# Third branch-B attention unit moved from the PE/ACT probability transpose to the VectorE block transpose, with the unit schedule shifted

A Trainium2 kernel in raw Bass, reviewed for correctness before it was run.

## The reference

~~~python
import jax, jax.numpy as jnp
from jax import lax
import numpy as np
D_MODEL = 2048
BATCH = 1
SEQ = 256
DEPTH = 2
HEAD_DIM = 128
ROT_DIM = HEAD_DIM // 4
ROPE_THETA = 500000.0
NORM_EPS = 1e-6
DIL_GROUPS = ((128, 1), (512, 4), (2048, 16))
A_SLOTS = D_MODEL // 512
A_HEADS = A_SLOTS * len(DIL_GROUPS)
A_WIDTH = A_SLOTS * HEAD_DIM
B_Q_HEADS = D_MODEL // 256
B_KV_HEADS = B_Q_HEADS // 4
B_HALF_WINDOW = 128
B_WIDTH = B_Q_HEADS * HEAD_DIM
C_HEADS = D_MODEL // 256
C_DK = 128
C_DV = 128
C_WIDTH = C_HEADS * C_DV
C_CHUNK = 64
N_BRANCHES = 3
SPLIT_SIZES = (
    3 * A_HEADS * HEAD_DIM,
    A_WIDTH,
    B_Q_HEADS * HEAD_DIM,
    B_KV_HEADS * HEAD_DIM,
    B_KV_HEADS * HEAD_DIM,
    B_WIDTH,
    C_HEADS * C_DK,
    C_HEADS * C_DK,
    C_HEADS * C_DK,
    C_HEADS * C_DV,
    C_WIDTH,
    N_BRANCHES * D_MODEL,
)
IN_COLS = sum(SPLIT_SIZES)
kernel_name = "hybrid_dilated_window_hgrn2_encoder"
def rms_norm(t, gain):
    t32 = t.astype(jnp.float32)
    y = t32 * lax.rsqrt(jnp.mean(t32 * t32, axis=-1, keepdims=True) + NORM_EPS)
    return (y * gain.astype(jnp.float32)).astype(t.dtype)
def rope_tables(seq):
    pos = jnp.arange(seq, dtype=jnp.float32)
    inv_freq = ROPE_THETA ** (-jnp.arange(0, ROT_DIM, 2, dtype=jnp.float32) / ROT_DIM)
    ang = pos[:, None] * inv_freq[None, :]
    return jnp.cos(ang), jnp.sin(ang)
def apply_partial_rope(t, cos, sin):
    half = ROT_DIM // 2
    t32 = t.astype(jnp.float32)
    x1, x2, rest = t32[..., :half], t32[..., half:ROT_DIM], t32[..., ROT_DIM:]
    c, s = cos[:, None, :], sin[:, None, :]
    return jnp.concatenate([x1 * c - x2 * s, x2 * c + x1 * s, rest], axis=-1).astype(t.dtype)
def banded_window_attention(q, k, v, half_window, sink=None):
    bsz, L, hq, dh = q.shape
    hkv = k.shape[2]
    grp = hq // hkv
    blk = half_window
    nb = -(-L // blk)
    lp = nb * blk
    pad = lp - L
    q = jnp.pad(q, ((0, 0), (0, pad), (0, 0), (0, 0)))
    kpad = ((0, 0), (blk, pad + blk), (0, 0), (0, 0))
    k = jnp.pad(k, kpad)
    v = jnp.pad(v, kpad)
    def three_blocks(t):
        t = t.reshape(bsz, nb + 2, blk, hkv, dh)
        return jnp.concatenate([t[:, :-2], t[:, 1:-1], t[:, 2:]], axis=2)
    kb, vb = three_blocks(k), three_blocks(v)
    qb = q.reshape(bsz, nb, blk, hkv, grp, dh)
    s = jnp.einsum('bnqhgd,bnkhd->bnhgqk', qb, kb,
                   preferred_element_type=jnp.float32) * (dh ** -0.5)
    qpos = jnp.arange(lp).reshape(nb, blk)
    kpos = (jnp.arange(nb)[:, None] - 1) * blk + jnp.arange(3 * blk)[None, :]
    rel = kpos[:, None, :] - qpos[:, :, None]
    valid = (jnp.abs(rel) <= half_window) & (kpos[:, None, :] >= 0) & (kpos[:, None, :] < L)
    s = jnp.where(valid[None, :, None, None], s, -jnp.inf)
    m = jnp.max(s, axis=-1, keepdims=True)
    if sink is not None:
        sink_b = sink.astype(jnp.float32).reshape(1, 1, hkv, grp, 1, 1)
        m = jnp.maximum(m, sink_b)
    p = jnp.exp(s - m)
    denom = jnp.sum(p, axis=-1, keepdims=True)
    if sink is not None:
        denom = denom + jnp.exp(sink_b - m)
    o = jnp.einsum('bnhgqk,bnkhd->bnqhgd', p / denom, vb.astype(jnp.float32))
    lse = (m + jnp.log(denom))[..., 0].transpose(0, 1, 4, 2, 3)
    o = o.reshape(bsz, lp, hq, dh)[:, :L]
    lse = lse.reshape(bsz, lp, hq)[:, :L]
    return o, lse
def dilated_attention(q, k, v):
    bsz, s, _, dh = q.shape
    outs, lses = [], []
    for g, (window, dil) in enumerate(DIL_GROUPS):
        hs = slice(g * A_SLOTS, (g + 1) * A_SLOTS)
        def gather(t):
            t = t[:, :, hs].reshape(bsz, s // dil, dil, A_SLOTS, dh)
            return t.transpose(0, 2, 1, 3, 4).reshape(bsz * dil, s // dil, A_SLOTS, dh)
        o, lse = banded_window_attention(gather(q), gather(k), gather(v), window // (2 * dil))
        o = o.reshape(bsz, dil, s // dil, A_SLOTS, dh).transpose(0, 2, 1, 3, 4).reshape(bsz, s, A_SLOTS, dh)
        lse = lse.reshape(bsz, dil, s // dil, A_SLOTS).transpose(0, 2, 1, 3).reshape(bsz, s, A_SLOTS)
        outs.append(o)
        lses.append(lse)
    w = jax.nn.softmax(jnp.stack(lses), axis=0)
    out = jnp.einsum('gbsh,gbshd->bshd', w, jnp.stack(outs))
    return out.reshape(bsz, s, A_WIDTH)
def gla_chunk_scan(q, k, log_f, v):
    bsz, s, h, dk = q.shape
    dv = v.shape[-1]
    n = s // C_CHUNK
    def to_chunks(t):
        return t.reshape(bsz, n, C_CHUNK, h, t.shape[-1]).transpose(1, 0, 3, 2, 4)
    causal = jnp.tril(jnp.ones((C_CHUNK, C_CHUNK), dtype=bool))[:, :, None]
    def step(state, inp):
        qx, kx, lfx, vx = inp
        b = jnp.cumsum(lfx, axis=2)
        rel = b[:, :, :, None, :] - b[:, :, None, :, :]
        decay = jnp.exp(jnp.where(causal, rel, -jnp.inf))
        scores = jnp.einsum('bhtk,bhsk,bhtsk->bhts', qx, kx, decay)
        o = (jnp.einsum('bhts,bhsv->bhtv', scores, vx)
             + jnp.einsum('bhtk,bhkv->bhtv', qx * jnp.exp(b), state))
        b_last = b[:, :, -1:, :]
        state = (state * jnp.exp(b_last)[:, :, 0, :, None]
                 + jnp.einsum('bhsk,bhsv->bhkv', kx * jnp.exp(b_last - b), vx))
        return state, o
    state0 = jnp.zeros((bsz, h, dk, dv), jnp.float32)
    _, o = lax.scan(step, state0, (to_chunks(q), to_chunks(k), to_chunks(log_f), to_chunks(v)))
    return o.transpose(1, 0, 3, 2, 4).reshape(bsz, s, h, dv)
def hgrn2_bidirectional(q, f_fwd, f_bwd, inp, gate, lb, norm_gain):
    bsz, s, _ = q.shape
    def heads(t, d):
        return t.reshape(bsz, s, C_HEADS, d).astype(jnp.float32)
    qh = jax.nn.silu(heads(q, C_DK))
    vh = heads(inp, C_DV)
    lb = lb.reshape(C_HEADS, C_DK)
    log_lb = jnp.log(lb)
    def gates(fz):
        fz = heads(fz, C_DK)
        log_f = jnp.logaddexp(log_lb, jnp.log1p(-lb) + jax.nn.log_sigmoid(fz))
        k = (1.0 - lb) * jax.nn.sigmoid(-fz)
        return log_f, k
    lf_f, k_f = gates(f_fwd)
    lf_b, k_b = gates(f_bwd)
    o_f = gla_chunk_scan(qh, k_f, lf_f, vh)
    flip = lambda t: jnp.flip(t, axis=1)
    o_b = flip(gla_chunk_scan(flip(qh), flip(k_b), flip(lf_b), flip(vh)))
    o = o_f + o_b
    o = o * lax.rsqrt(jnp.mean(o * o, axis=-1, keepdims=True) + NORM_EPS)
    o = o * norm_gain.astype(jnp.float32).reshape(C_HEADS, C_DV)
    return o.reshape(bsz, s, C_WIDTH) * jax.nn.silu(gate.astype(jnp.float32))
def setup_inputs(seed: int = 0) -> dict:
    key = jax.random.key(seed)
    ks = jax.random.split(key, 12)
    f32 = jnp.float32
    def dense(k, shape, fan_in):
        return jax.random.normal(k, shape, f32) * (fan_in ** -0.5)
    return {
        "x": jax.random.normal(ks[0], (BATCH, SEQ, D_MODEL), f32),
        "pre_norm": 1.0 + 0.05 * jax.random.normal(ks[1], (DEPTH, D_MODEL), f32),
        "post_norm": 1.0 + 0.05 * jax.random.normal(ks[2], (DEPTH, D_MODEL), f32),
        "w_in": dense(ks[3], (DEPTH, D_MODEL, IN_COLS), D_MODEL),
        "sink_logits": 0.5 * jax.random.normal(ks[4], (DEPTH, B_Q_HEADS), f32),
        "hgrn_lower_bounds": 0.5 * jax.random.normal(ks[5], (DEPTH, C_HEADS * C_DK), f32),
        "hgrn_norm": 1.0 + 0.05 * jax.random.normal(ks[6], (DEPTH, C_WIDTH), f32),
        "w_branch_a": dense(ks[7], (DEPTH, A_WIDTH, D_MODEL), A_WIDTH),
        "w_branch_b": dense(ks[8], (DEPTH, B_WIDTH, D_MODEL), B_WIDTH),
        "w_branch_c": dense(ks[9], (DEPTH, C_WIDTH, D_MODEL), C_WIDTH),
        "w_out": dense(ks[10], (DEPTH, D_MODEL, D_MODEL), D_MODEL),
    }
def reference(x, pre_norm, post_norm, w_in, sink_logits, hgrn_lower_bounds, hgrn_norm,
              w_branch_a, w_branch_b, w_branch_c, w_out):
    bsz, s, _ = x.shape
    cos, sin = rope_tables(s)
    lb_all = jnp.cumsum(jax.nn.softmax(hgrn_lower_bounds.astype(jnp.float32), axis=0), axis=0)
    lb_all = lb_all - lb_all[0:1]
    split_points = [int(p) for p in np.cumsum(SPLIT_SIZES)[:-1]]
    for layer in range(DEPTH):
        xn = rms_norm(x, pre_norm[layer])
        proj = xn @ w_in[layer]
        (a_qkv, a_gate, b_q, b_k, b_v, b_gate,
         c_q, c_ff, c_fb, c_i, c_gate, merge) = jnp.split(proj, split_points, axis=-1)
        a_qkv = a_qkv.reshape(bsz, s, 3, A_HEADS, HEAD_DIM)
        qa = apply_partial_rope(a_qkv[:, :, 0], cos, sin)
        ka = apply_partial_rope(a_qkv[:, :, 1], cos, sin)
        ya = dilated_attention(qa, ka, a_qkv[:, :, 2]) * jax.nn.silu(a_gate.astype(jnp.float32))
        qb = apply_partial_rope(b_q.reshape(bsz, s, B_Q_HEADS, HEAD_DIM), cos, sin)
        kb = apply_partial_rope(b_k.reshape(bsz, s, B_KV_HEADS, HEAD_DIM), cos, sin)
        vb = b_v.reshape(bsz, s, B_KV_HEADS, HEAD_DIM)
        ob, _ = banded_window_attention(qb, kb, vb, B_HALF_WINDOW, sink=sink_logits[layer])
        yb = ob.reshape(bsz, s, B_WIDTH) * jax.nn.silu(b_gate.astype(jnp.float32))
        yc = hgrn2_bidirectional(c_q, c_ff, c_fb, c_i, c_gate, lb_all[layer], hgrn_norm[layer])
        g = jax.nn.sigmoid(merge.astype(jnp.float32)).reshape(bsz, s, N_BRANCHES, D_MODEL)
        dt = x.dtype
        y = (g[:, :, 0] * (ya.astype(dt) @ w_branch_a[layer])
             + g[:, :, 1] * (yb.astype(dt) @ w_branch_b[layer])
             + g[:, :, 2] * (yc.astype(dt) @ w_branch_c[layer]))
        out = y.astype(dt) @ w_out[layer]
        x = x + rms_norm(out, post_norm[layer])
    return x
_drawn_inputs = setup_inputs
def setup_inputs(seed=0):
    import zlib
    import numpy as np
    out = dict(_drawn_inputs(seed))
    spreads = {}
    factors = {'sink_logits': 8.0}
    for name, (base, spread) in spreads.items():
        noise = np.random.default_rng([zlib.crc32(name.encode()), seed]).standard_normal(out[name].shape)
        drawn = base * np.exp(spread * noise) if base else spread * noise
        out[name] = __import__('jax').numpy.asarray(drawn.astype(out[name].dtype))
    for name, factor in factors.items():
        out[name] = (out[name] * factor).astype(out[name].dtype)
    return out
~~~

## The kernel before

This version passed the check below.

Parts that the change does not touch are left out, as marked.

~~~python
from collections import namedtuple
from contextlib import ExitStack
import numpy as np
import concourse.bass as bass
from concourse import mybir
ALU = mybir.AluOpType
ACT = mybir.ActivationFunctionType
AX = mybir.AxisListType
F32 = mybir.dt.float32
F32R = mybir.dt.float32r
BF16 = mybir.dt.bfloat16
U8 = mybir.dt.uint8
P = 128
D = 2048
T = 256
MT = T // P
DEPTH = 2
KT = D // P
CW = 512
QK = 4
TILE = QK * CW
EPS = 1e-6
HD = 128
ROT = HD // 4
HALF = ROT // 2
THETA = 500000.0
SCALE = float(HD) ** -0.5
NEG = -1e30
GROUPS = ((128, 1), (512, 4), (2048, 16))
NG = len(GROUPS)
assert GROUPS[0][1] == 1 and all(dil % MT == 0 for _, dil in GROUPS[1:])
A_COLS = T + (NG - 1) * P
MASK_COLS = A_COLS + T
SLOTS = D // 512
BQ = D // 256
BKV = BQ // 4
BWIN = 128
CH = D // 256
LEVELS = 8
TINY = 1e-18
LN_TINY = float(-np.log(TINY))
CHUNKS = [("rope_qa", g, KT) for g in range(NG)] + [("rope_ka", g, KT) for g in range(NG)]
CHUNKS += [("v_a", g, KT) for g in range(NG)] + [("gate_a", 0, KT)]
CHUNKS += [("gate_b", 0, KT), ("gate_b", 1, KT), ("rope_qb", 0, KT), ("rope_qb", 1, KT), ("rope_kv", 0, KT)]
for _g in range(2):
    CHUNKS += [(k, _g, KT) for k in ("c_q", "c_zf", "c_zb", "c_v", "gate_c")]
for _b, _k in (("a", SLOTS), ("b", BQ), ("c", CH)):
    for _j in range(4):
        CHUNKS += [("merge_" + _b, _j, KT), ("z_" + _b, _j, _k)]
CHUNKS += [("out", j, KT) for j in range(4)]
STEP_OF = []
STEPS = []
for _c, (_kind, _i, _k) in enumerate(CHUNKS):
    STEP_OF.append(len(STEPS))
    STEPS += [(_c, q) for q in range(_k // QK)]
NSTEPS = len(STEPS)
OUT0 = len(CHUNKS) - 4
STEPS[STEP_OF[OUT0]:STEP_OF[OUT0 + 2]] = [(OUT0 + i, q) for i in range(2) for q in range(3)] + [(OUT0, 3), (OUT0 + 1, 3)]
ENDS = {_s: _c for _s, (_c, _q) in enumerate(STEPS) if _q == CHUNKS[_c][2] // QK - 1}
def end_of(kind, i):
    c = [n for n, x in enumerate(CHUNKS) if x[:2] == (kind, i)][0]
    return STEP_OF[c] + CHUNKS[c][2] // QK - 1
TURNED = [c for c, x in enumerate(CHUNKS) if x[0].startswith("rope") or x[0] in ("c_q", "c_zf", "c_zb")]
ROPED = [c for c in TURNED if CHUNKS[c][0].startswith("rope")]
MERGES = [c for c, x in enumerate(CHUNKS) if x[0].startswith("merge")]
A_UNITS = SLOTS * MT
B_UNITS = BKV * MT
UNITS = [end_of("v_a", NG - 1) + 2 + 2 * u for u in range(A_UNITS)]
UNITS += [end_of("rope_kv", 0) + 5 + 2 * u for u in range(B_UNITS)]
TURN_A = UNITS[A_UNITS - 1] + 9
TURN_B = [UNITS[-1] + 6, UNITS[-1] + 8]
REC = [TURN_B[1] + 2 + 15 * u for u in range(4)]
FIRST_LEVEL = 7
Z_A_END = end_of("z_a", 3)
TURN_C = [Z_A_END + 1, Z_A_END + 3, REC[3] + 5, REC[3] + FIRST_LEVEL + 11]
LANDING = 4
ROUNDED = 3
assert NSTEPS % LANDING == 0
SP_EXTRA = TURN_C[3] + 3 + LANDING
assert TURN_C[3] + 2 < end_of("z_c", 0) and SP_EXTRA + 6 < STEP_OF[CHUNKS.index(("out", 0, KT))]
APART_AT = 6
MASKS_AT = 7
PART_AT = [10, 12, 14, 16]
TOTAL = DEPTH * NSTEPS
assert STEP_OF[1] == LANDING and NSTEPS - STEP_OF[OUT0 + 3] == LANDING
X_TILES = [(0, 0), (1, 0), (0, 1), (1, 1), (2, 0), (2, 1), (3, 0), (3, 1)]
X_LAST = [(p, m) for m in range(MT) for p in range(4)]
WARM = 11
SILUS = [c for c, x in enumerate(CHUNKS) if x[0].startswith("gate") or x[0] == "c_q"]
SPLIT = 1280
PIECE = D // 4
PARAMS = KT + CH + BQ + DEPTH * CH + 1
def build(nc, W, X, X_TURNED, CONST, MASKS, LMASKS, PAR, POST, OUT):
    out_v = OUT.rearrange("b (m p) d -> p (b m) d", p=P)
    x_v = X.rearrange("b (m p) d -> p (b m) d", p=P)
    with ExitStack() as ctx:
        def sb(name, shape, dt=F32):
            return ctx.enter_context(nc.sbuf_tensor(name, shape, dt))
        def sem(name):
            return ctx.enter_context(nc.semaphore(name))
        K1 = 1024
        base = (nc.sbuf_base + 31) // 32 * 32
        place = (base + K1 - 1) // K1 * K1
        sb("arena_fence", [P, (place - base + 76 * K1) // 4])
        arena = nc.alloc_sbuf_tensor_at("arena", [P, 76 * K1 // 4], F32, offset=place)
        w_place = nc.sbuf_base
        assert w_place == place + 76 * K1
        sb("weights_fence", [P, LANDING * TILE])
# ... lines 109 to 132 left out
        def piece(at, shape, dt=F32):
            n = int(np.prod(shape))
            v = arena[:, at * K1 // 4: at * K1 // 4 + n]
            if len(shape) == 2:
                return v.rearrange("p (a b) -> p a b", b=shape[1])
            if len(shape) == 3:
                return v.rearrange("p (a b c) -> p a b c", b=shape[1], c=shape[2])
            return v
# ... lines 141 to 153 left out
        PI = piece(40, [2, 512])
        RX = piece(44, [2, 512])
        EQ = piece(48, [4, 512])
# ... lines 157 to 196 left out
        acc = [ctx.enter_context(nc.psum_tensor(f"acc{i}", [P, MT * CW], F32)) for i in range(2)]
        side = [ctx.enter_context(nc.psum_tensor(f"side{i}", [P, MT * CW], F32)) for i in range(2)]
# ... lines 199 to 218 left out
        names = """acc_free0 acc_free1 x_landed
            x_squared x_rstd_ready sorter_ready rstd_sorted apart_ready x_turned xT_hi_ready xT_ready
            staged roped turned tanhed scored masked probs probs_turned probs_copied attended
            normed branch_turned branch_hi branch_lo lb_ready rec_prep rec_exp logs_ready mixed grams
            decays scanned kept rec_out rec_squared rec_rstd_ready rec_y gated summed out_half out_squared out_summed
# ... lines 224 to 236 left out
        for j in range(4):
            turns.append((end_of("z_c", j) + 2, y[:, :, j * CW:(j + 1) * CW], 4, yT_hi[:, 4 * j:4 * j + 4, :],
                          yT_lo[:, 4 * j:4 * j + 4, :], None,
                          flat(y_turned)))
        TURN_AT = {t[0]: n for n, t in enumerate(turns)}
        def split_at(s):
            return TURN_AT.get(s - 2)
        def lhs(c, k):
            kind = CHUNKS[c][0]
            if kind == "out":
                return yT_hi[:, k, :], yT_lo[:, k, :]
            if kind == "z_a" or (kind == "z_c" and k < 4):
                return aT_hi[:, k, :], aT_lo[:, k, :]
            if kind == "z_b":
                return bT_hi[:, k, :], bT_lo[:, k, :]
            if kind == "z_c":
                return cT_hi[:, k - 4, :], cT_lo[:, k - 4, :]
            if kind in ("gate_a", "v_a"):
                return xP_hi[:, k, :], xP_lo[:, k, :]
            return xT_hi[:, k, :], xT_lo[:, k, :]
        def halves(v, level):
            w = v.rearrange("p (n two l) -> p n two l", two=2, l=1 << level)
            return w[:, :, 0, :], w[:, :, 1, :]
        def apart(v):
            return v.rearrange("p (t m) -> p m t", m=MT)
        def unit(u):
            if u < A_UNITS:
                h, m = divmod(u, MT)
                q = [apart(qaT[:, g * SLOTS + h, :])[:, m] for g in range(NG)]
                k = [apart(kaT[:, g * SLOTS + h, :]) for g in range(NG)]
                return q, [k[0]] + [v[:, m] for v in k[1:]], m
            kv, m = divmod(u - A_UNITS, MT)
            q = [qbT[:, 4 * kv + i, m * P:(m + 1) * P] for i in range(4)]
            return q, [kbT[:, kv, :]] * 4, m
        def key_tiles(u):
            if u < A_UNITS:
                return [(t * P, 0, t) for t in range(MT)] + [(T + (g - 1) * P, g, u % MT) for g in range(1, NG)]
            return [(257 * i + t * P, i, t) for i in range(4) for t in range(MT)]
        LAST = len(UNITS) - 1
        def attended_at(u):
            return UNITS[u] + (5 if u < A_UNITS or u == LAST else 3)
        def rec_views(u):
            g, j = u // 2, 2 * (u % 2)
            flat = lambda v: v[:, j:j + 2, :].rearrange("p h t -> p (h t)")
            return flat(cq[g]), cz_both[g][:, :, j * T:(j + 2) * T], cv[g], gate_c[g], 4 * g + j, j
        def keys(l):
            return EQ[:, 1 + (l + 1) % 2]
        def crossed(v, first, apart_by, level, step=1):
            w = v.rearrange("p a b -> p (a b)") if len(v.shape) == 3 else v
            n, length = 512 >> (level + 1), 1 << level
            at = w[:, first:first + 1]
            return bass.AP(at.tensor, at.offset, [at.ap[0], [apart_by, 2], [2 * length, n], [step, length]])
        def parted(dst, src, i):
            cols = slice(4 * i, 4 * i + 4)
            return (dst[:, cols, :].rearrange("p k (m t) -> p k m t", m=MT),
                    src[:, cols, :].rearrange("p k (t m) -> p k m t", m=MT).bitcast(F32))
        def tile_of(v, tile):
            p, m = tile
            return v[:, m, p * PIECE:(p + 1) * PIECE]
        def x_bank(n):
            return side[n % 4 // 2][:, n % 2 * 512:n % 2 * 512 + 512]
        def turn_x(pe, S, n):
            p, m = X_TILES[n]
            if n >= 4:
                pe.wait_ge(S.xT_ready, 4 * (n - 3))
            for i in range(4):
                k = 4 * p + i
                ins = pe.transpose(x_bank(n)[:, i * P:(i + 1) * P], x_sb[:, m, k * P:(k + 1) * P], ident)
            ins.then_inc(S.x_turned, 1)
        def split_x_hi(act, S, n):
            p, m = X_TILES[n]
            act.wait_ge(S.x_turned, n + 1)
            for i in range(4):
                k = 4 * p + i
                act.activation(xT_hi[:, k, m * P:(m + 1) * P], x_bank(n)[:, i * P:(i + 1) * P], ACT.Copy,
                               scale=pre_gain[:, k:k + 1]).then_inc(S.xT_hi_ready, 1)
        def split_x_lo(dve, S, n):
            p, m = X_TILES[n]
            cols = slice(m * P, (m + 1) * P)
# ... lines 316 to 344 left out
        DVE_COLS, POOL_COLS = slice(0, SPLIT), slice(SPLIT, TILE)
        def evacuated(eng, S, c):
            if c in TURNED:
                eng.wait_ge(S.staged, TURNED.index(c) + 1)
            else:
                eng.wait_ge((S.acc_free0, S.acc_free1)[c % 2], len([x for x in range(c % 2, c + 1, 2) if x not in TURNED]))
        with nc.Block() as block:
            @block.sync
            def _(sp):
# ... lines 354 to 375 left out
                for layer in range(DEPTH):
                    S = of_layer[layer]
# ... lines 378 to 410 left out
            def _(pool):
# ... lines 412 to 425 left out
                for layer in range(DEPTH):
                    S = of_layer[layer]
# ... lines 428 to 469 left out
            def _(act):
# ... lines 471 to 491 left out
                for layer in range(DEPTH):
                    S = of_layer[layer]
# ... lines 494 to 532 left out
                    for s in range(3, NSTEPS):
# ... lines 534 to 546 left out
                        if c is not None:
# ... lines 548 to 570 left out
                                    if layer:
                                        act.wait_ge(x_stored, 128 * layer)
                                if kind == "gate_c":
                                    act.wait_ge(S.branch_turned, 1)
                                scaled(dst, accv[acc_of(layer, c)], ACT.Tanh, half_rstd_apart if kind == "gate_a" else half_rstd, S.tanhed)
                            elif kind.startswith("merge"):
                                n = MERGES.index(c)
                                if n == 0:
                                    act.wait_ge(S.turned, len(TURNED))
                                elif n <= 4:
                                    act.wait_ge(S.gated, n)
                                else:
                                    act.wait_ge(S.summed, n - 4)
                                scaled(stage, accv[acc_of(layer, c)], ACT.Tanh, half_rstd, (S.acc_free0, S.acc_free1)[c % 2])
                            elif kind == "out":
                                act.wait_ge(S.summed, 8)
                                if i:
                                    act.wait_ge(S.out_squared, 2 * i)
                                for m in range(MT):
                                    out_square(layer, i, m)
                        c = ENDS.get(s - 5)
                        if c is not None and CHUNKS[c][0] == "c_q":
                            act.wait_ge(S.turned, TURNED.index(c) + 1)
                            act.activation(q_tanh, cq[CHUNKS[c][1]], ACT.Tanh, scale=0.5).then_inc(S.tanhed, 1)
                        for u, s0 in enumerate(UNITS):
                            if s == s0 + 2:
                                act.wait_ge(S.masked, u + 1)
                                b = u % 2
                                if u < A_UNITS:
                                    act.activation(scores_a[b], scores_a[b], ACT.Exp, bias=nmax[:, b, 0:1],
                                                   scale=SCALE, accum_out=dens[:, b, 0:1]).then_inc(S.probs, 1)
                                else:
                                    for i in range(4):
                                        v = scores[:, 257 * i:257 * i + 257]
                                        ins = act.activation(v, v, ACT.Exp, bias=nmax[:, b, i:i + 1], scale=SCALE,
                                                             accum_out=dens[:, b, i:i + 1])
                                        if i == 3:
                                            ins.then_inc(S.probs, 1)
                            if s == s0 + 3 and A_UNITS <= u < LAST:
                                act.wait_ge(S.probs_turned, u - A_UNITS + 1)
                                act.wait_ge(S.attended, u)
                                n = P * len(key_tiles(u))
                                act.activation(probsT[:, 0:n], side[1][:, 0:n], ACT.Copy).then_inc(S.probs_copied, 1)
                        n = split_at(s)
                        if n is not None:
                            _, _, blocks, dst, _, gain, ps = turns[n]
                            act.wait_ge(S.branch_turned, n + 1)
                            src = ps.rearrange("p (i t) -> p i t", t=T)
                            if n == 0:
                                for m in range(MT):
                                    ins = act.activation(dst.rearrange("p i (t m) -> p i m t", m=MT)[:, :, m],
                                                         src[:, :, m * P:(m + 1) * P], ACT.Copy, scale=0.5)
                                ins.then_inc(S.branch_hi, 1)
                            elif gain is None:
                                act.activation(dst, src, ACT.Copy, scale=0.5).then_inc(S.branch_hi, 1)
                            else:
                                for i in range(blocks):
                                    ins = act.activation(dst[:, i], src[:, i], ACT.Copy, scale=gain[:, i:i + 1])
                                ins.then_inc(S.branch_hi, 1)
                        for u in range(4):
                            d = s - REC[u]
                            head = rec_views(u)[4]
                            if d == 1:
                                if u == 0:
                                    act.wait_ge(S.branch_turned, 3)
                                else:
                                    act.wait_ge(S.grams, (LEVELS + 1) * u)
                                act.wait_ge(S.turned, TURNED.index(CHUNKS.index(("c_zb", u // 2, KT))) + 1)
                                act.activation(EQ[:, 0:2], rec_views(u)[1], ACT.Abs).then_inc(S.rec_exp, 1)
                                act.wait_ge(S.rec_exp, 5 * u + 1)
                                act.activation(EQ[:, 0:2], EQ[:, 0:2], ACT.Exp, scale=-1.0).then_inc(S.rec_exp, 1)
                                act.wait_ge(S.rec_exp, 5 * u + 2)
                                act.activation(EQ[:, 2:4], EQ[:, 0:2], ACT.Ln, bias=1.0).then_inc(S.rec_exp, 1)
                            if d == 3:
                                act.wait_ge(S.rec_prep, 2 * u + 1)
                                act.activation(EQ[:, 2:4], PI, ACT.Exp)
                                act.activation(EQ[:, 0:2], RX, ACT.Exp, scale=-1.0).then_inc(S.rec_exp, 1)
# ... lines 648 to 682 left out
            def _(dve):
# ... lines 684 to 695 left out
                def out_chunk(layer, i):
                    S = of_layer[layer]
# ... lines 698 to 705 left out
                def renew(layer, tile):
                    S, (p, m) = of_layer[layer], tile
                    dve.wait_ge(S.out_rstd, m + 1)
                    if p < 3 or m == 1 or layer + 1 < DEPTH:
                        evacuated(dve, S, OUT0 + p)
                    dve.scalar_tensor_tensor(out=tile_of(x_sb, tile), in0=tile_of(y, tile), scalar=rstd[:, m:m + 1],
# ... lines 712 to 743 left out
                def turn_probs(b, blocks):
# ... lines 745 to 749 left out
                    return ins
                def turn_last_probs(blocks):
                    by_head = lambda v: v.rearrange("p (i k) -> p i k", i=4)[:, :, 0:T].rearrange("p i (t k) -> p i t k", k=P)
                    by_tile = lambda v: v.rearrange("p (i t q) -> p i t q", i=4, q=P)
# ... lines 754 to 769 left out
                for layer in range(DEPTH):
                    S = of_layer[layer]
# ... lines 772 to 790 left out
                    else:
                        B = of_layer[layer - 1]
# ... lines 793 to 812 left out
                    for s in range(3, NSTEPS):
# ... lines 814 to 862 left out
                                    ins = dve.scalar_tensor_tensor(out=PI[:, :, cols], in0=z[:, :, cols],
                                                                   scalar=lb_tiny[:, head + h:head + h + 1],
                                                                   in1=EQ[:, 2:4, cols], op0=ALU.mult, op1=ALU.add)
                                ins.then_inc(S.logs_ready, 1)
                            l = d - FIRST_LEVEL
                            if 0 <= l < LEVELS:
                                dve.wait_ge(S.grams, nine + l + 1)
                                src = side[0][:, (nine + l) % 2 * 512:(nine + l) % 2 * 512 + 512].rearrange(
                                    "p (b t) -> p b t", t=P)
                                if l == 0:
                                    if u:
                                        dve.wait_ge(S.rec_out, u)
                                    ins = dve.tensor_copy(S_diag, src)
                                else:
                                    dve.wait_ge(S.kept, nine + l)
                                    ins = dve.copy_predicated(S_diag, lmasks[:, l - 1:l, :].broadcast_to([P, 4, P]), src)
                                ins.then_inc(S.kept, 1)
                                dve.wait_ge(S.decays, LEVELS * u + l + 1)
                                dve.tensor_tensor(EQ[:, 3], q, EQ[:, 0], ALU.mult).then_inc(S.mixed, 1)
                            if d == FIRST_LEVEL + 8:
                                dve.wait_ge(S.grams, nine + LEVELS + 1)
                                dve.tensor_copy(S_off, side[0][:, (nine + LEVELS) % 2 * 512:(nine + LEVELS) % 2 * 512 + 512]
                                                .rearrange("p (b t) -> p b t", t=P)).then_inc(S.kept, 1)
                            if d == FIRST_LEVEL + 10:
                                dve.wait_ge(S.rec_rstd_ready, u + 1)
                                evacuated(dve, S, CHUNKS.index(("gate_c", u // 2, KT)))
                                for h in range(2):
                                    for m in range(MT):
                                        i = h * MT + m
                                        part = gate[:, m, (j + h) * HD:(j + h + 1) * HD]
                                        ins = dve.scalar_tensor_tensor(out=part, in0=side[1][:, i * P:(i + 1) * P],
                                                                       scalar=rec_rstd[:, i:i + 1], in1=part,
                                                                       op0=ALU.mult, op1=ALU.mult)
                                ins.then_inc(S.rec_y, 1)
                        for u, s0 in enumerate(UNITS):
                            b = u % 2
                            m = unit(u)[2]
                            nh = 1 if u < A_UNITS else 4
                            if s == s0 + 1:
                                dve.wait_ge(S.scored, u + 1)
                                if u > A_UNITS:
                                    dve.wait_ge(S.probs_turned, u - A_UNITS)
                                if u < A_UNITS:
                                    if u >= 2:
                                        dve.wait_ge(S.probs_copied, u - 1)
                                    v = scores_a[b]
                                    link(dve.tensor_tensor(v, side[0][:, 0:A_COLS], masks[:, m, 0:A_COLS], ALU.add))
                                    link(dve.reduce_max(smax[:, b, 0:1], v, AX.X))
                                else:
                                    v = scores.rearrange("p (i t) -> p i t", i=4)
                                    kv = (u - A_UNITS) // MT
                                    dve.tensor_copy(v[:, :, T], sink[:, 4 * kv:4 * kv + 4])
                                    link(dve.tensor_tensor(v[:, :, 0:T], side[0][:, :].rearrange("p (i t) -> p i t", i=4),
                                                           masks[:, m:m + 1, A_COLS:MASK_COLS].broadcast_to([P, 4, T]), ALU.add))
                                    link(dve.reduce_max(smax[:, b, :], v, AX.X))
                                dve.tensor_scalar(nmax[:, b, 0:nh], smax[:, b, 0:nh], -SCALE, None, ALU.mult).then_inc(S.masked, 1)
                            if s == s0 + 3:
                                dve.wait_ge(S.probs, u + 1)
                                if 2 <= u < A_UNITS:
                                    dve.wait_ge(S.normed, u - 1)
                                link(dve.reciprocal(rden[:, b, 0:nh], dens[:, b, 0:nh]))
                                by_query = rstd_apart if u < A_UNITS else x_rstd
                                link(dve.tensor_scalar(rden[:, b, 0:nh], rden[:, b, 0:nh], by_query[:, m:m + 1], None, ALU.mult))
                            if u < A_UNITS and s == s0 + 3:
                                if u >= 2:
                                    dve.wait_ge(S.attended, u - 1)
                                turn_probs(b, range(8))
                            if u < A_UNITS and s == s0 + 4:
                                turn_probs(b, range(8, 16)).then_inc(S.probs_copied, 1)
                            if u == LAST and s == s0 + 3:
                                dve.wait_ge(S.attended, u)
                                turn_last_probs(range(8))
                            if u == LAST and s == s0 + 4:
                                turn_last_probs(range(8, 16)).then_inc(S.probs_copied, 1)
                            if s == attended_at(u) + 1:
                                dve.wait_ge(S.attended, u + 1)
                                for i in range(nh):
                                    if u < A_UNITS:
                                        if u == 0:
                                            evacuated(dve, S, CHUNKS.index(("gate_a", 0, KT)))
                                        h = u // MT
                                        part = gate_a[:, m, h * HD:(h + 1) * HD]
                                    else:
                                        part = gate_b[:, (u - A_UNITS) // MT, m, i * HD:(i + 1) * HD]
                                    ins = dve.scalar_tensor_tensor(out=part, in0=side[1][:, i * P:(i + 1) * P],
                                                                   scalar=rden[:, b, i:i + 1], in1=part,
                                                                   op0=ALU.mult, op1=ALU.mult)
                                ins.then_inc(S.normed, 1)
                        n = split_at(s)
                        if n is not None:
                            _, _, blocks, hi_, lo_, gain, ps = turns[n]
                            dve.wait_ge(S.branch_hi, n + 1)
                            src = ps.rearrange("p (i t) -> p i t", t=T)
                            if n == 0:
                                in_order = lambda v: v.rearrange("p i (t m) -> p i m t", m=MT)
                                for m in range(MT):
                                    ins = dve.scalar_tensor_tensor(
                                        out=in_order(lo_)[:, :, m], in0=src[:, :, m * P:(m + 1) * P], scalar=0.5,
                                        in1=in_order(hi_.bitcast(F32))[:, :, m], op0=ALU.mult, op1=ALU.subtract)
                                ins.then_inc(S.branch_lo, 1)
                            elif gain is None:
                                dve.scalar_tensor_tensor(out=lo_, in0=src, scalar=0.5, in1=hi_.bitcast(F32), op0=ALU.mult,
                                                         op1=ALU.subtract).then_inc(S.branch_lo, 1)
                            else:
                                for i in range(blocks):
                                    ins = dve.scalar_tensor_tensor(out=lo_[:, i], in0=src[:, i], scalar=gain[:, i:i + 1],
                                                                   in1=hi_[:, i].bitcast(F32), op0=ALU.mult, op1=ALU.subtract)
                                ins.then_inc(S.branch_lo, 1)
                        c = ENDS.get(s - 1)
                        if c is not None and CHUNKS[c][0].startswith("z_"):
                            kind, j, _ = CHUNKS[c]
# ... lines 974 to 1011 left out
                        for k in range(2):
                            n = TURN_AT.get(s - k)
                            if n is not None:
                                if n == 0:
                                    dve.wait_ge(S.normed, A_UNITS)
                                elif n <= 2:
                                    dve.wait_ge(S.normed, A_UNITS + B_UNITS)
                                elif n <= 6:
                                    dve.wait_ge(S.rec_y, n - 2)
# ... lines 1021 to 1049 left out
            def _(pe):
                def mm(out, a, b, start=True, stop=True):
                    return pe.matmul(out, a, b, start=start, stop=stop)
                def hi_pass(s, order, halves_):
# ... lines 1054 to 1056 left out
                    if q == 0 and halves_[0] == 0:
                        if c >= 2:
                            evacuated(pe, S, c - 2)
                        elif layer:
                            evacuated(pe, of_layer[layer - 1], len(CHUNKS) - 2 + c)
                    if kind == "v_a" and i == 0 and q == 0:
                        pe.wait_ge(S.parted_hi, 4)
# ... lines 1064 to 1155 left out
                            ins = mm(dst[:, b * P:(b + 1) * P], keys(l)[:, h * T + st * P:h * T + (st + 1) * P],
                                     qq[:, h * T + tt * P:h * T + (tt + 1) * P])
                        ins.then_inc(S.grams, 1)
                pe.wait_ge(warm_ready, 1)
                for _ in range(WARM):
                    mm(side[1][:, 512:512 + P], warm[:, :], warm[:, :])
                for layer in range(DEPTH):
                    S = of_layer[layer]
                    first_two_steps()
                    for s in range(2, NSTEPS - 2):
                        hi_pass(s, by_part if s < STEP_OF[1] else by_tile, [0, 1])
                        level_grams(s)
                        lo_pass(s, [0, 1]).then_inc(pe_step, 1)
                        if s == APART_AT:
                            pe.wait_ge(S.x_rstd_ready, 1)
                            pe.wait_ge(S.sorter_ready, 1)
                            for m in range(MT):
                                ins = mm(side[1][:, 4 * m:4 * m + 4], wide[:, m * P:(m + 1) * P], small[:, 22:26])
                            ins.then_inc(S.rstd_sorted, 1)
                        for u, s0 in enumerate(UNITS):
                            q, k, m = unit(u)
                            if s == s0:
                                if u == 0:
                                    pe.wait_ge(S.turned, 2 * NG)
                                elif u == A_UNITS:
                                    pe.wait_ge(S.turned, len(ROPED))
                                    pe.wait_ge(S.branch_lo, 1)
                                if u:
                                    pe.wait_ge(S.masked, u)
                                for i in range(len(q)):
                                    if u >= A_UNITS:
                                        out = side[0][:, i * T:(i + 1) * T]
                                    elif i == 0:
                                        out = side[0][:, 0:T].rearrange("p (m t) -> p m t", m=MT)
                                    else:
                                        out = side[0][:, T + (i - 1) * P:T + i * P]
                                    ins = mm(out, q[i], k[i])
                                ins.then_inc(S.scored, 1)
                            if s == s0 + 2 and A_UNITS <= u < LAST:
                                pe.wait_ge(S.probs, u + 1)
                                pe.wait_ge(S.normed, u)
                                for n, (at, _, _) in enumerate(key_tiles(u)):
                                    ins = pe.transpose(side[1][:, n * P:(n + 1) * P], scores[:, at:at + P], ident)
                                ins.then_inc(S.probs_turned, 1)
                            if s == attended_at(u):
                                pe.wait_ge(S.probs_copied, u + 1)
                                if 0 < u < A_UNITS or u == LAST:
                                    pe.wait_ge(S.normed, u)
                                if u == 0:
                                    for g in range(NG):
                                        evacuated(pe, S, CHUNKS.index(("v_a", g, KT)))
                                tiles_ = key_tiles(u)
                                for n, (_, i, t) in enumerate(tiles_):
                                    w = (probsT_a[u % 2] if u < A_UNITS else probsT)[:, n * P:(n + 1) * P]
                                    if u < A_UNITS:
                                        h = u // MT
                                        ins = mm(side[1][:, 0:P], w, va[:, i, t, h * HD:(h + 1) * HD],
                                                 start=(n == 0), stop=(n == len(tiles_) - 1))
                                    else:
                                        kv = (u - A_UNITS) // MT
                                        ins = mm(side[1][:, i * P:(i + 1) * P], w, vb[:, t, kv * HD:(kv + 1) * HD],
                                                 start=(t == 0), stop=(t == MT - 1))
                                ins.then_inc(S.attended, 1)
                        for u in range(4):
                            d = s - REC[u]
                            _, _, v, _, _, j = rec_views(u)
                            nine = (LEVELS + 1) * u
                            if d == FIRST_LEVEL + 8:
                                pe.wait_ge(S.kept, nine + LEVELS + 1)
                                evacuated(pe, S, CHUNKS.index(("c_v", u // 2, KT)))
                                if u:
                                    pe.wait_ge(S.rec_y, u)
                                for h in range(2):
                                    for tt in range(MT):
                                        i = h * MT + tt
                                        o = side[1][:, i * P:(i + 1) * P]
                                        mm(o, S_diag[:, i], v[:, tt, (j + h) * HD:(j + h + 1) * HD], stop=False)
                                        ins = mm(o, S_off[:, h * MT + 1 - tt], v[:, 1 - tt, (j + h) * HD:(j + h + 1) * HD],
                                                 start=False)
                                ins.then_inc(S.rec_out, 1)
                    last_two_steps()
def constants():
    pos = np.arange(T, dtype=np.float32)
    freq = np.float32(THETA) ** (-np.arange(0, ROT, 2, dtype=np.float32) / np.float32(ROT))
    ang = (pos[:, None] * freq[None, :]).astype(np.float32)
# ... lines 1241 to 1263 left out
W_IN_ORDER = [0, 1, 2, 3, 4, 5, 6, 7, 8, 9, 13, 14, 10, 11, 12, 15, 17, 19, 21, 23, 16, 18, 20, 22, 24]
# ... lines 1265 to 1274 left out
def kernel(x, pre_norm, post_norm, w_in, sink_logits, hgrn_lower_bounds, hgrn_norm, w_branch_a, w_branch_b,
# ... lines 1276 to 1295 left out
    aps = [nc.dram_tensor(n, a.shape, mybir.dt.from_np(a.dtype), kind="ExternalInput").ap() for n, a in arrays.items()]
    out = nc.dram_tensor("x_out", x.shape, F32, kind="ExternalOutput").ap()
# ... lines 1298 to 1301 left out
~~~

## The change

The last branch-B attention unit already had its probabilities turned by VectorE in 32x32 blocks over two steps, which spares PE eight transposes and ScalarE a PSUM copy. This version gives the unit before it the same treatment, through `BY_DVE`. The last unit starts one step later, so that the second half of the earlier unit's turn comes just ahead of the masking that refills `scores`. Attention times, waits and everything derived from `UNITS[-1]` move accordingly.

~~~diff
--- before.py
+++ after.py
@@ -66,8 +66,9 @@
 A_UNITS = SLOTS * MT
 B_UNITS = BKV * MT
 UNITS = [end_of("v_a", NG - 1) + 2 + 2 * u for u in range(A_UNITS)]
 UNITS += [end_of("rope_kv", 0) + 5 + 2 * u for u in range(B_UNITS)]
+UNITS[-1] += 1
 TURN_A = UNITS[A_UNITS - 1] + 9
 TURN_B = [UNITS[-1] + 6, UNITS[-1] + 8]
 REC = [TURN_B[1] + 2 + 15 * u for u in range(4)]
 FIRST_LEVEL = 7
@@ -271,11 +272,11 @@
         def key_tiles(u):
             if u < A_UNITS:
                 return [(t * P, 0, t) for t in range(MT)] + [(T + (g - 1) * P, g, u % MT) for g in range(1, NG)]
             return [(257 * i + t * P, i, t) for i in range(4) for t in range(MT)]
-        LAST = len(UNITS) - 1
+        BY_DVE = len(UNITS) - 2
         def attended_at(u):
-            return UNITS[u] + (5 if u < A_UNITS or u == LAST else 3)
+            return UNITS[u] + (5 if u < A_UNITS or u >= BY_DVE else 3)
         def rec_views(u):
             g, j = u // 2, 2 * (u % 2)
             flat = lambda v: v[:, j:j + 2, :].rearrange("p h t -> p (h t)")
             return flat(cq[g]), cz_both[g][:, :, j * T:(j + 2) * T], cv[g], gate_c[g], 4 * g + j, j
@@ -605,9 +606,9 @@
                                         ins = act.activation(v, v, ACT.Exp, bias=nmax[:, b, i:i + 1], scale=SCALE,
                                                              accum_out=dens[:, b, i:i + 1])
                                         if i == 3:
                                             ins.then_inc(S.probs, 1)
-                            if s == s0 + 3 and A_UNITS <= u < LAST:
+                            if s == s0 + 3 and A_UNITS <= u < BY_DVE:
                                 act.wait_ge(S.probs_turned, u - A_UNITS + 1)
                                 act.wait_ge(S.attended, u)
                                 n = P * len(key_tiles(u))
                                 act.activation(probsT[:, 0:n], side[1][:, 0:n], ACT.Copy).then_inc(S.probs_copied, 1)
@@ -897,11 +898,13 @@
                         for u, s0 in enumerate(UNITS):
                             b = u % 2
                             m = unit(u)[2]
                             nh = 1 if u < A_UNITS else 4
+                            if u == BY_DVE + 1 and s == s0 + 1:
+                                turn_last_probs(range(8, 16)).then_inc(S.probs_copied, 1)
                             if s == s0 + 1:
                                 dve.wait_ge(S.scored, u + 1)
-                                if u > A_UNITS:
+                                if A_UNITS < u <= BY_DVE:
                                     dve.wait_ge(S.probs_turned, u - A_UNITS)
                                 if u < A_UNITS:
                                     if u >= 2:
                                         dve.wait_ge(S.probs_copied, u - 1)
@@ -928,12 +931,12 @@
                                     dve.wait_ge(S.attended, u - 1)
                                 turn_probs(b, range(8))
                             if u < A_UNITS and s == s0 + 4:
                                 turn_probs(b, range(8, 16)).then_inc(S.probs_copied, 1)
-                            if u == LAST and s == s0 + 3:
+                            if u >= BY_DVE and s == s0 + 3:
                                 dve.wait_ge(S.attended, u)
                                 turn_last_probs(range(8))
-                            if u == LAST and s == s0 + 4:
+                            if u == BY_DVE + 1 and s == s0 + 4:
                                 turn_last_probs(range(8, 16)).then_inc(S.probs_copied, 1)
                             if s == attended_at(u) + 1:
                                 dve.wait_ge(S.attended, u + 1)
                                 for i in range(nh):
@@ -1190,17 +1193,17 @@
                                     else:
                                         out = side[0][:, T + (i - 1) * P:T + i * P]
                                     ins = mm(out, q[i], k[i])
                                 ins.then_inc(S.scored, 1)
-                            if s == s0 + 2 and A_UNITS <= u < LAST:
+                            if s == s0 + 2 and A_UNITS <= u < BY_DVE:
                                 pe.wait_ge(S.probs, u + 1)
                                 pe.wait_ge(S.normed, u)
                                 for n, (at, _, _) in enumerate(key_tiles(u)):
                                     ins = pe.transpose(side[1][:, n * P:(n + 1) * P], scores[:, at:at + P], ident)
                                 ins.then_inc(S.probs_turned, 1)
                             if s == attended_at(u):
                                 pe.wait_ge(S.probs_copied, u + 1)
-                                if 0 < u < A_UNITS or u == LAST:
+                                if 0 < u < A_UNITS or u >= BY_DVE:
                                     pe.wait_ge(S.normed, u)
                                 if u == 0:
                                     for g in range(NG):
                                         evacuated(pe, S, CHUNKS.index(("v_a", g, KT)))
~~~

## The check

The check is the build for the chip, then a run in the instruction-level simulator with its race detector on. The run must end, and the outputs must be finite and agree with the reference within bounds. The ways it can end:

A. it passes
B. a data race: two accesses to the same memory (SBUF, PSUM or DRAM) that nothing orders, a PSUM bank conflict among them
C. a semaphore race: a wait that different increments can meet, or an increment or clear that is not ordered with a wait and can change what the wait sees
D. deadlock or hang: instructions wait on each other for ever, whether the build finds the cycle, the simulator stops, or the run times out
E. NaN or inf turns up in an output or on the way
F. wrong values: finite, but they differ from the reference by more than the check allows
G. a read of memory that was never written or still holds another tile's data, or an access out of bounds
H. the build refuses the kernel: no space, an operand or instruction that the hardware rules do not allow, or a check of the builder such as low-precision accumulation
I. the chip stops the program with an error

## The review, before the run

**Schedule.** `A_UNITS` is 8 and `B_UNITS` is 4. B units now start at steps 64, 66, 68 and 71, and `BY_DVE` is 10.
- Unit 10: scored 68, masked 69, exp 70, first half turned 71, second half 72, attended 73, normed 74.
- Unit 11: scored 71, masked 72, exp 73, turned 74 and 75, attended 76, normed 77.
- `TURN_B` becomes [77, 79], `REC` becomes [81, 96, 111, 126] and `TURN_C` becomes [120, 122, 131, 144].
- Both asserts hold: 146 < 149 and 157 < 168.

**`scores`, least trusted.** There is one `scores` buffer for all B units. At step 72 VectorE runs `turn_last_probs(range(8, 16)).then_inc(S.probs_copied, 1)`, which reads half of columns 0:T of each head for unit 10. In the same step it writes those columns for unit 11 with `dve.tensor_tensor(v[:, :, 0:T], ...)`.

Between the two stand only `dve.wait_ge(S.scored, 12)` and a copy of the sink column. PE raises `scored` to 12 after waiting for `masked` 11, which VectorE gave at step 69. It therefore says nothing about the turn. The old wait on `probs_turned` is now limited to `A_UNITS < u <= BY_DVE`, and nothing replaces it for unit 11. Only VectorE program order separates the reads from the write.

The rest of the kernel does not rely on program order in this situation:
- The A units have the same hazard on `scores_a[b]` and guard it with `dve.wait_ge(S.probs_copied, u - 1)`. In the A phase only VectorE raises that semaphore.
- `rden` is guarded by `if 2 <= u < A_UNITS: dve.wait_ge(S.normed, u - 1)`. This too is VectorE waiting for its own earlier reads before it overwrites.
- `S_diag` waits on VectorE's own `kept`.

The `rden` guard covers only units that no other engine's chain orders. For B units, `attended` already implies the needed `normed`. Such exact waits suggest that the detector counts an unwaited same-engine overlap as unordered. The missing line would be `dve.wait_ge(S.probs_copied, u)` before the masking.

**`probsT`.** Unit 10's first half waits for `attended` 10, so PE has finished unit 9. Unit 11's waits for `attended` 11. Safe.

**`probs_copied`.** VectorE gives 8 for A, ScalarE gives 2 for units 8 and 9, and VectorE gives 2 more. PE waits for 11 and 12. The 11th increment follows `attended` 10, which itself needed the 10th. Counts and order are right.

**`probs_turned`.** PE gives 2. Visible waits ask for 1 and 2 only, so there is no hang in the code shown.

**`side[1]`.** Unit 10's attention waits for `normed` 10 and unit 11's for 11, through `u >= BY_DVE`. VectorE has read the bank before PE writes it. Safe.

**`side[0]`.** Unit 11's scores wait for `masked` 11, after unit 10's scores were read. Safe.

**`rden` and `dens`.** Unit 11 writes `rden[:, 1]` at step 74, after unit 10's branch in the same loop waited for `attended` 11. PE gave that after waiting for `normed` 10, so unit 9's read is finished. ScalarE's `dens` writes follow `masked`. Safe.

**ScalarE exp of unit 11.** It waits for `masked` 12, after unit 10's turn. The masking at step 72 follows `probs` 11, waited for at step 71. Safe.

**Deadlock.** Each wait for units 10 and 11 at step s needs an event from an earlier step, or from earlier code in the same step on the same engine. `REC` and `TURN_B` move together. `TURN_C[0]` and `TURN_C[1]` stay at 120 and 122, seven or more steps after `REC[1] + 17` = 113.

**Values.** `turn_last_probs` depends on the layouts of `scores` and `probsT`, which are the same for units 10 and 11. The order by head and tile matches `key_tiles`. In-order execution would give correct numbers, so wrong values are unlikely.

Chances: A 23%, B 67%, C 2%, D 3%, E 0.5%, F 2%, G 1%, H 1%, I 0.5%.

Forecast: B.

## The result

The version failed with a data race.

~~~text
RaceCondition: Single-core race (core 0)
WRITE(wide) without proper synchronization with prior op READ(wide) which is DVE instruction #550, but this WRITE is only synchronized with DVE instructions through #549.
Prior Instruction I-4911 : DVE StreamTranspose wait:S[attended_0]>=10 out=[dt.float32@wide_set+1028:[[2052, 32], [128, 8], [1, 32]]] in=[dt.float32@wide_set:[[2052, 32], [257, 4], [128, 2], [1, 32]]] 
Current Instruction I-4937 : DVE TensorTensor out=[dt.float32@wide_set:[[2052, 128], [257, 4], [1, 256]]] in=[dt.float32@side0_set:[[1024, 128], [1, 1024]], dt.bfloat16@masks_set+1280:[[1536, 128], [0, 4], [1, 256]]] op=AluOpType.add  update:S[dve_chain]++1
~~~

## The repair

A later version passed the same check. Against the failing version:

~~~diff
--- before.py
+++ after.py
@@ -899,18 +899,20 @@
                             b = u % 2
                             m = unit(u)[2]
                             nh = 1 if u < A_UNITS else 4
                             if u == BY_DVE + 1 and s == s0 + 1:
                                 turn_last_probs(range(8, 16)).then_inc(S.probs_copied, 1)
                             if s == s0 + 1:
                                 dve.wait_ge(S.scored, u + 1)
                                 if A_UNITS < u <= BY_DVE:
                                     dve.wait_ge(S.probs_turned, u - A_UNITS)
+                                if u > BY_DVE:
+                                    dve.wait_ge(S.probs_copied, u)
                                 if u < A_UNITS:
                                     if u >= 2:
                                         dve.wait_ge(S.probs_copied, u - 1)
                                     v = scores_a[b]
                                     link(dve.tensor_tensor(v, side[0][:, 0:A_COLS], masks[:, m, 0:A_COLS], ALU.add))
                                     link(dve.reduce_max(smax[:, b, 0:1], v, AX.X))
                                 else:
                                     v = scores.rearrange("p (i t) -> p i t", i=4)
                                     kv = (u - A_UNITS) // MT
~~~

## Why

The fault is an overwrite of `scores` on VectorE with no semaphore wait that orders it after VectorE's own earlier reads.

**Before the change.** Unit 10's probabilities were read out of `scores` by PE transposes, and `S.probs_turned` counted them. Before unit 11 refilled `scores`, VectorE waited for that count under `if u > A_UNITS:`. Unit 11 was the only branch-B unit turned by VectorE, and no later unit in the layer refilled the buffer.

**After the change.** `BY_DVE` is 10, so VectorE turns units 10 and 11, and PE raises `probs_turned` only for units 8 and 9. The wait was narrowed to `if A_UNITS < u <= BY_DVE:`. The narrowing itself was needed: unit 11 would have asked for 3 from a semaphore that now reaches 2. Nothing took its place for unit 11.

**Order of events.** Unit 10 starts at step 68 and unit 11 at step 71.
- Step 71: after `dve.wait_ge(S.attended, u)`, VectorE runs `turn_last_probs(range(8))` for unit 10.
- Step 72: it runs `turn_last_probs(range(8, 16))`, waits for `scored` 12, copies the sink column, then writes columns 0:T of each head with `dve.tensor_tensor(v[:, :, 0:T], ...)`.

`scored` 12 goes back to PE's wait for `masked` 11, which VectorE gave at step 69. It cannot cover the reads of steps 71 and 72.

**The message.** The prior instruction is a StreamTranspose with `wait:S[attended_0]>=10`. A turn waits for 10 only as the first transpose of unit 10's first half, so it belongs to step 71. Its input `[[2052, 32], [257, 4], [128, 2], [1, 32]]` lies inside the write's `[[2052, 128], [257, 4], [1, 256]]`. The transpose is DVE #550 and the write is ordered only through #549. Every later transpose of both halves is then unordered too, although only one pair is printed. The sink copy writes column 256 of each head, which the turn does not read.

What supplies the order through #549 is not shown. The `link` calls on `rden` just before the turn are the likely source, but the body of `link` is left out.

**The repair.** It adds `if u > BY_DVE:` with `dve.wait_ge(S.probs_copied, u)`. For unit 11 this waits for 11. Eight increments come from the A units, two from ScalarE for units 8 and 9, and the eleventh from the last transpose of unit 10's second half. The twelfth comes from the same engine later, so no other increment can meet the wait early. It stands after the second half and before the masking, so it covers both halves. It gives the overwrite a real completion to wait for and does not merely quiet the check. The repaired version passed.

**What has nothing to do with it.** The waits on `normed` for `u >= BY_DVE`, the new attended times, the moved `REC` and `TURN_B` steps and the ScalarE and PE conditions are unchanged in the passing version. `UNITS[-1] += 1` also stays. It places the second half and the masking in one step, but program order alone did not satisfy the detector.

Whether the failing version's numbers would have been right is not shown, because the run stopped at the race.

## On a chip

No harm on a chip is shown. The Trainium skill's "VectorE: DVE Perf Modes" page measures an unwaited same-engine read after write returning stale data, and says one intervening VectorE instruction removed it; here the hazard is a write after a read, and the sink copy stands between the last transpose and the masking. What is established is that the detector did not take VectorE's program order as ordering for this pair, and the page gives no measurement that clears this case.

## The review in hindsight

The review was right in cause, letter and remedy. The deciding step was following `scored` 12 back to its origin: "It therefore says nothing about the turn." It then noticed that the narrowed `probs_turned` wait had no replacement for unit 11.

The second support was reading the kernel's own habits. The `probs_copied` guard on `scores_a[b]` and the `normed` guard on `rden` make VectorE wait for its own earlier reads, which pointed to a detector that does not accept program order. The line it proposed, `dve.wait_ge(S.probs_copied, u)` before the masking, is the wait the repair adds.

One small flaw: it described the unordered reads as those of `turn_last_probs(range(8, 16))` in step 72. The instruction the tool names belongs to the first half, in step 71, which was just as unordered. The proposed wait covers both halves, so the conclusion was unaffected.

## What to carry to other kernels

When work moves from one engine to another, list every wait on the old engine's semaphore; each may also have been guarding the reuse of a buffer. If such a wait is dropped because its increments are gone, put one on the new reader's completion in its place, even when the reader and the next writer are now the same engine. This race detector refused an overwrite after a read that only VectorE program order separated, and it passed once a wait on the last read's semaphore stood before the write.
